# A change to a kernel

A Trainium2 kernel in Tile. Each change is traced through the code before it is run; then its result is given, and at the end why.

## The inputs

From the reference program:

~~~python
D_MODEL = 1024
BATCH = 1
SEQ = 256
DEPTH = 2
GRID_W = 64
CTX_LEN = 256
N_EVEN = (DEPTH + 1) // 2
N_ODD = DEPTH // 2
MOD_CHUNKS = 6
DN_HEADS = 4
DN_DK = 128
DN_DV = 128
DN_SHORT_CONV = 5
DN_CHUNK = 64
QK_W = DN_HEADS * DN_DK
V_W = DN_HEADS * DN_DV
QKV_W = 2 * QK_W + V_W
AB_W = 2 * 2 * DN_HEADS
Z_W = V_W
DN_W = V_W
FN_GROUPS = 4
FN_GROUP_W = 128
FN_W = FN_GROUPS * FN_GROUP_W
HYB_IN_W = QKV_W + AB_W + Z_W + FN_W
MIX_W = DN_W + FN_W
CONF_D = D_MODEL
CONF_K = 31
MOE_EXPERTS = 32
MOE_GROUPS = 8
EXPERTS_PER_GROUP = MOE_EXPERTS // MOE_GROUPS
MOE_GROUP_SCORE_K = 2
MOE_TOP_K = 2
MOE_FF = 512
NORM_EPS = 1e-6
POS_BASE = 10000.0
kernel_name = 'hybrid_deltanet_fnet_conformer_moe_dit'
_drawn_inputs = setup_inputs
def setup_inputs(seed: int = 0) -> dict:
    key = jax.random.key(seed)
    ks = jax.random.split(key, 28)
    f32 = jnp.float32
    d = D_MODEL
    def nrm(k, shape, scale):
        return jax.random.normal(k, shape, f32) * scale
    dt = jnp.exp(jax.random.uniform(ks[11], (N_EVEN, 2, DN_HEADS), f32, math.log(1e-3), math.log(1e-1)))
    return {
        'x': nrm(ks[0], (BATCH, SEQ, d), 1.0),
        'c': nrm(ks[1], (BATCH, d), 1.0),
        'ctx': nrm(ks[2], (BATCH, CTX_LEN, d), 1.0),
        'c_ctx': nrm(ks[3], (d,), 1.0),
        'ada_w': nrm(ks[4], (DEPTH, d, MOD_CHUNKS * d), 0.5 * d ** -0.5),
        'ada_b': nrm(ks[5], (DEPTH, MOD_CHUNKS * d), 0.02),
        'norm1_g': 1.0 + nrm(ks[6], (DEPTH, d), 0.05),
        'norm2_g': 1.0 + nrm(ks[7], (DEPTH, d), 0.05),
        'hyb_w_in': nrm(ks[8], (N_EVEN, d, HYB_IN_W), d ** -0.5),
        'dn_conv_w': nrm(ks[9], (N_EVEN, DN_SHORT_CONV, QKV_W), DN_SHORT_CONV ** -0.5),
        'dn_a_log': jnp.log(jax.random.uniform(ks[10], (N_EVEN, 2, DN_HEADS), f32, 1.0, 16.0)),
        'dn_dt_bias': dt + jnp.log(-jnp.expm1(-dt)),
        'dn_onorm_g': 1.0 + nrm(ks[12], (N_EVEN, DN_DV), 0.05),
        'hyb_w_out': nrm(ks[13], (N_EVEN, MIX_W, d), MIX_W ** -0.5),
        'conf_w1': nrm(ks[14], (N_ODD, d, 2 * CONF_D), d ** -0.5),
        'conf_b1': nrm(ks[15], (N_ODD, 2 * CONF_D), 0.02),
        'conf_dw_w': nrm(ks[16], (N_ODD, CONF_K, CONF_D), CONF_K ** -0.5),
        'conf_dw_b': nrm(ks[17], (N_ODD, CONF_D), 0.02),
        'conf_ln_g': 1.0 + nrm(ks[18], (N_ODD, CONF_D), 0.05),
        'conf_ln_b': nrm(ks[19], (N_ODD, CONF_D), 0.02),
        'conf_w2': nrm(ks[20], (N_ODD, CONF_D, d), CONF_D ** -0.5),
        'conf_b2': nrm(ks[21], (N_ODD, d), 0.02),
        'router_w': nrm(ks[22], (d, MOE_EXPERTS), d ** -0.5),
        'router_bias': nrm(ks[23], (MOE_EXPERTS,), 0.01),
        'moe_w_gate': nrm(ks[24], (DEPTH, MOE_EXPERTS, d, MOE_FF), d ** -0.5),
        'moe_w_up': nrm(ks[25], (DEPTH, MOE_EXPERTS, d, MOE_FF), d ** -0.5),
        'moe_w_down': nrm(ks[26], (DEPTH, MOE_EXPERTS, MOE_FF, d), MOE_FF ** -0.5),
        'final_g': 1.0 + nrm(ks[27], (d,), 0.05),
    }
def setup_inputs(seed=0):
    import zlib
    import numpy as np
    out = dict(_drawn_inputs(seed))
    spreads = {}
    factors = {'ctx': 2.998,
     'c_ctx': 4.466,
     'dn_onorm_g': 4.13,
     'conf_b1': 8.0,
     'conf_dw_b': 8.0,
     'conf_ln_g': 6.789,
     'conf_ln_b': 8.0,
     'conf_b2': 8.0}
    for name, (base, spread) in spreads.items():
        noise = np.random.default_rng([zlib.crc32(name.encode()), seed]).standard_normal(out[name].shape)
        drawn = base * np.exp(spread * noise) if base else spread * noise
        out[name] = jnp.asarray(drawn.astype(out[name].dtype))
    for name, factor in factors.items():
        out[name] = (out[name] * factor).astype(out[name].dtype)
    return out
~~~

## The kernel

This version passes the check below. Parts that the changes do not touch are left out, as marked.

~~~python
import math
from contextlib import ExitStack
import numpy as np
import concourse.bass as bass
import concourse.tile as tile
from concourse import mybir
F32 = mybir.dt.float32
I32 = mybir.dt.int32
AF = mybir.ActivationFunctionType
# ... lines 10 to 16 stand in the diff
T = 256
NH = 4
EPS = 1e-6
QSCALE = 128.0 ** -0.5
# ... lines 21 to 24 left out
def _layout(table, items):
    off = 0
    for name, n in items:
        table[name] = (off, off + n)
        off += n
    return off
LEVELS = (8, 16)
N_CM = _layout(CONST_COLS, [
    ("ident", 128), ("ones", 128), ("tlt", 128), ("slot", 128), ("fold", 128), ("sel2", 8), ("selab", 32),
    ("rank_l", 16), ("iota8", 8), ("pr", 16), ("pc", 256),
# ... lines 35 to 41 stand in the diff
    ("ada_b", 96), ("n1", 16), ("n2", 16), ("cw", 60), ("b1", 16), ("dww", 248), ("dwb", 8),
    ("lng", 8), ("lnb", 8), ("b2", 8), ("fin", 8),
])
N_ROW = _layout(ROW_COLS, [("rb", 32), ("alog", 8), ("dtb", 8), ("on", 128)])
def _consts():
    cm = np.zeros((P, N_CM), np.float32)
    cx = np.zeros((P, N_CX), np.float32)
    def put(name, a):
        c, tab = (cm, CONST_COLS) if name in CONST_COLS else (cx, MIX_COLS)
        lo, hi = tab[name]
        c[:, lo:hi] = np.asarray(a, np.float32).reshape(P, hi - lo)
    i = np.arange(P)
    r, q = i[:, None], i[None, :]
    same = (r // 64) == (q // 64)
    lt, gt, le, ge = (same & (r < q)), (same & (r > q)), (same & (r <= q)), (same & (r >= q))
    def two(f, b):
        return np.stack([f, b], 1)
# ... lines 59 to 63 left out
    put("ident", np.eye(P))
    put("lhs_d", two(gt, lt))
    put("rg_m", two(chunk(le), chunk(ge)))
    put("cum", two(le, ge))
    put("half", two(np.broadcast_to(r < 64, (P, P)), np.broadcast_to(r >= 64, (P, P))))
    put("strict", two(chunk(lt), chunk(gt)))
    put("incl", two(chunk(le), chunk(ge)) * QSCALE)
    a, b = (i % 32)[:, None], np.arange(32)[None, :]
    lev = []
    for s in LEVELS:
# ... lines 74 to 80 stand in the diff
    put("bd4", ((i % 32)[:, None] // 8) == np.arange(4)[None])
    put("tlt", r < q)
    put("ones", np.ones((P, P)))
    s2 = np.zeros((P, 8))
# ... lines 85 to 90 left out
    put("sel2", s2)
    put("selab", sab)
    t = np.arange(T)
    ang = 2 * np.pi * ((t[:, None] * t[None, :]) % T) / T
    put("cs", (np.cos(ang) / 16.0).reshape(2, P, T).transpose(1, 0, 2))
    put("ss", (np.sin(ang) / 16.0).reshape(2, P, T).transpose(1, 0, 2))
    angw = 2 * np.pi * ((i[:, None] * i[None, :]) % P) / P
    put("cw", np.cos(angw) / math.sqrt(128.0))
    put("sw", -np.sin(angw) / math.sqrt(128.0))
    put("slot", np.broadcast_to(i[None], (P, 128)))
    put("fold", (r == q % 64))
    ii, jj = np.arange(4)[:, None], np.arange(4)[None, :]
    put("rank_l", np.broadcast_to((jj < ii).reshape(1, 16), (P, 16)))
    put("iota8", np.broadcast_to(np.arange(8)[None] + 100.0, (P, 8)))
    quarter = D // 4
    omega = (1.0 / np.power(np.float32(10000.0), np.arange(quarter, dtype=np.float32) / np.float32(quarter))).astype(np.float32)
    def axis(n):
        an = np.arange(n, dtype=np.float32)[:, None] * omega[None, :]
        return np.concatenate([np.sin(an), np.cos(an)], -1)
    put("pr", axis(T // 64).T.reshape(4, P, 4).transpose(1, 0, 2))
    put("pc", axis(64).T.reshape(4, P, 64).transpose(1, 0, 2))
    return cm, cx
class Ring:
    def __init__(self, nc, plan):
        self.nc = nc
        self.plan = plan
        self.at = {}
        self.issued = 0
        self.queue = {}
        self.free = []
    def add(self, tiles):
        self.free = list(tiles) + self.free
        self.pump()
    def pump(self):
        while self.issued < len(self.plan):
            kind, src = self.plan[self.issued]
            if kind is None:
                self.nc.sync.dma_start(*src)
                self.issued += 1
                continue
            if not self.free:
                return
            t = self.free.pop(0)
            shp = list(src.shape)
            v = t if len(shp) == 2 else t.rearrange("p (a b) -> p a b", a=shp[1])
            self.nc.sync.dma_start(v, src)
            self.at[self.issued] = t
            self.queue.setdefault(kind, []).append(self.issued)
            self.issued += 1
    def can(self, kind, n):
        return len(self.queue.get(kind, ())) >= n
    def take(self, n, kind="w"):
        q = self.queue[kind]
        ids, self.queue[kind] = q[:n], q[n:]
        assert len(ids) == n
        return ids, [self.at[j] for j in ids]
    def done(self, ids):
        for i in ids:
            self.free.append(self.at.pop(i))
        self.pump()
    def state(self):
        return dict(self.at), self.issued, {k: list(v) for k, v in self.queue.items()}, list(self.free)
    def restore(self, st):
        self.at, self.issued, self.queue, self.free = dict(st[0]), st[1], {k: list(v) for k, v in st[2].items()}, list(st[3])
class Streams:
# ... lines 156 to 158 left out
    def add(self, gen, prio, ready=None):
        self.s.append([self.t if ready is None else ready, prio, len(self.s), gen])
    def run(self):
        while self.s:
            can = [x for x in self.s if x[0] <= self.t]
# ... lines 164 to 174 left out
def build(nc, tc, A, ctx, dbg=None):
    dbg = dbg or {}
    ve, se, ge, te = nc.vector, nc.scalar, nc.gpsimd, nc.tensor
    cst = ctx.enter_context(tc.tile_pool(name="cst", bufs=1))
    cm = cst.tile([P, N_CM], F32, name="cm")
    col = cst.tile([P, N_COL], F32, name="col")
    row = cst.tile([P, N_ROW], F32, name="row")
    xT = cst.tile([P, KT, T], F32, name="xT")
    cv = cst.tile([P, KT, 2], F32, name="cv")
    rw = cst.tile([P, KT, 32], F32, name="rw")
    mods = cst.tile([P, 2, 48], F32, name="mods")
    modc = cst.tile([P, 16], F32, name="modc")
    eps = cst.tile([P, 1], F32, name="eps")
    sil = cst.tile([P, KT, 62], F32, name="sil")
    cx = None
    def C(name, r=None, **kw):
        if name in CONST_COLS:
            lo, hi = CONST_COLS[name]
            v = cm[:, lo:hi]
        else:
            lo, hi = MIX_COLS[name]
            v = cx[:, lo:hi]
        return v.rearrange(r, **kw) if r else v
    def CC(name):
        lo, hi = COL_COLS[name]
        return col[:, lo:hi]
    def RR(name):
        lo, hi = ROW_COLS[name]
        return row[:, lo:hi]
    ident = C("ident")
    ones = C("ones")
    q = nc.sync
    q.dma_start(cv, A["cv"])
    q.dma_start(cm, A["cm"])
    q.dma_start(xT, A["xin"])
    q.dma_start(col, A["col"])
    ve.memset(eps, EPS)
    ge.memset(sil, 0.0)
    se.activation(sil[:, :, 30:32], cv, AF.Silu)
    def blk(ap, j):
        b = ap[:, 512 * j:512 * (j + 1)].rearrange("(k p) f -> p k f", p=P)
        return [b[:, 0:4], b[:, 4:8]]
    def rsqrt_bc(out, ps, scale):
        se.activation(out, ps, AF.Ln, bias=eps, scale=scale)
        se.activation(out, out, AF.Exp, scale=-0.5)
    def MOD(l, i):
        return mods[:, l, 8 * i:8 * i + 8]
    def wblk():
        ids, (a, b) = ring.take(2)
        va = a.rearrange("p (k f) -> p k f", k=4)
        vb = b.rearrange("p (k f) -> p k f", k=4)
        return ids, lambda k, lo, hi: (va if k < 4 else vb)[:, k % 4, lo:hi]
    def slots(name, n):
        pool = ctx.enter_context(tc.tile_pool(name=name, bufs=1, side=RIGHT, reuse_waits="tile"))
        return [pool.tile([P, 2048], F32, name=f"{name}_{i}") for i in range(n)]
    def expert_plan(l, e):
        out = []
        for w in (A["gate"], A["up"]):
            v = w[l, e].rearrange("(p k) f -> p (k f)", p=P)
            out += [v[:, 0:2048], v[:, 2048:4096]]
        for h in range(2):
            out.append(A["down"][l, e, 256 * h:256 * h + 256].rearrange("(k p) d -> p k d", p=P))
        return out
    with ExitStack() as c0:
        ma = c0.enter_context(tc.tile_pool(name="ma", bufs=1))
        h2 = c0.enter_context(tc.tile_pool(name="h2", bufs=2))
        pps = c0.enter_context(tc.tile_pool(name="pps", bufs=1, space=PSUM))
        cx = ma.tile([P, N_CX], F32, name="cx")
        wab = ma.tile([P, KT, 32], F32, name="wab")
# ... lines 244 to 266 stand in the diff
            add("w", expert_plan(0, e))
        for j in range(2):
            add("w", blk(A["conf_w1"], j) + blk(A["conf_w1"], j + 2))
        for j in range(2):
            add("w", blk(A["conf_w2"], j))
        for e in range(32):
# ... lines 273 to 278 stand in the diff
        vtm = ma.tile([P, NH, 4, 128], F32, name="vtm")
        ftm = ma.tile([P, 2, 512], F32, name="ftm")
# ... lines 281 to 311 stand in the diff
            for i in range(4):
                te.matmul(pm[:, 8 * i:8 * i + 8], sb[:, 128 * i:128 * i + 128], C("sel2"), start=True, stop=True)
            bias = CC("ada_b")[:, 0:16].rearrange("p (b i) -> p b i", i=4)
            src = pm[:, 0:32].rearrange("p (i b m) -> p b i m", i=4, m=2)
            ve.tensor_tensor(mods[:, 0, 0:16].rearrange("p (b i) -> p b i", i=4), src[:, :, :, 0], bias, op=ALU.add)
            ve.tensor_tensor(modc[:, 0:16].rearrange("p (b i) -> p b i", i=4), src[:, :, :, 1], bias, op=ALU.add)
# ... lines 318 to 343 stand in the diff
        def bt4(m, n=4):
            return m.unsqueeze(2).to_broadcast([m.shape[0], 2, n, m.shape[-1]])
        def hps(name):
            return pps.tile([P, 512], F32, name=name, tag="hd", bufs=4)
        def head(hd):
            dh = [slice(4 * d + hd, 4 * d + hd + 1) for d in range(2)]
            gv = gt_.rearrange("p t (d h) -> p d t h", d=2)[:, :, :, hd]
            bv = bt_.rearrange("p t (d h) -> p d t h", d=2)[:, :, :, hd]
            rg = h2.tile([P, 2, 4, 64], F32, name="rg", tag="A")
# ... lines 353 to 365 stand in the diff
                te.matmul(pkv[:, tt], kT[:, hd, 128 * tt:128 * tt + 128], kT[:, hd, 128 * tt:128 * tt + 128], start=True, stop=True)
            yield 1.4, 0.2
            pd = hps("pd")
            pdv = pd.rearrange("p (d t c) -> p d t c", d=2, t=4)
            for d in range(2):
                te.matmul(pd[:, 256 * d:256 * d + 256], C("lhs_d")[:, 128 * d:128 * d + 128], rg[:, d], start=True, stop=True)
# ... lines 372 to 386 stand in the diff
            ve.tensor_tensor(cmp_, C("d8").unsqueeze(1).to_broadcast([P, 8, 8]), cmp_, op=ALU.subtract)
            R = h2.tile([P, 8, 8, 8], F32, name="R", tag="A")
            ge.tensor_tensor(R, cmp_.unsqueeze(2).to_broadcast([P, 8, 8, 8]),
                             C("d8").unsqueeze(1).unsqueeze(3).to_broadcast([P, 8, 8, 8]), op=ALU.mult)
            yield 0.9, 7.0
            pA = hps("pA")
            te.matmul(pA, C("blk8"), R.rearrange("p s j c -> p (s j c)"), start=True, stop=True)
            pAv = pA.rearrange("p (d t j c) -> p d t j c", d=2, t=4, j=8)
            U8 = h2.tile([P, 2, 4, 8], F32, name="U8", tag="H")
            ve.tensor_copy(U8.rearrange("p d t c -> p (d t) c"), C("d8").unsqueeze(1).to_broadcast([P, 8, 8]))
            sub = h2.tile([P, 2, 4, 8], F32, name="sub", tag="I")
            for i in range(1, 8):
                for d in range(2):
                    c = i if d == 0 else 7 - i
                    js = slice(0, c + 1) if d == 0 else slice(c, 8)
                    ve.tensor_tensor(sub[:, d, :, js], pAv[:, d, :, js, c], U8[:, d, :, js], op=ALU.mult)
# ... lines 403 to 466 stand in the diff
                yield 0.0, 0.5
            pq = hps("pq")
            pqv = pq[:, 0:256].rearrange("p (t c) -> p t c", t=2)
            for tt in range(2):
                te.matmul(pqv[:, tt], kT[:, hd, 256 + 128 * tt:384 + 128 * tt], qT[:, hd, 128 * tt:128 * tt + 128], start=True, stop=True)
            Pm = h2.tile([P, 2, 2, 64], F32, name="Pm", tag=f"N{hd}", bufs=1)
            for hf in range(2):
                rs = slice(64 * hf, 64 * hf + 64)
                ve.tensor_tensor(Pm[rs], pqv[rs, :, rs].unsqueeze(1).to_broadcast([64, 2, 2, 64]), dI[rs], op=ALU.mult)
            yield 0.5, 0.1
            St = None
            for st in range(8):
                info = []
                for d in range(2):
                    g = st if d == 0 else ((3 - st) if st < 4 else (11 - st))
                    info.append((d, g, g // 2, slice(64 * (g % 2), 64 * (g % 2) + 64)))
                isx = st >= 4
                r_ = h2.tile([P, 128], F32, name="r_", tag=f"r{hd}", bufs=1)
                if st == 0:
                    for d, g, tt, rs in info:
                        ge.tensor_copy(r_[rs], vtm[rs, hd, tt])
                else:
                    px = hps("px")
                    for d, g, tt, rs in info:
                        te.matmul(px[rs, 0:128], kT[:, hd, 64 * g:64 * g + 64], St[:, d], start=True, stop=True)
                    for d, g, tt, rs in info:
                        ve.scalar_tensor_tensor(r_[rs], px[rs, 0:128], necg[rs, hd, st:st + 1], vtm[rs, hd, tt], op0=ALU.mult, op1=ALU.add)
                yield 0.35, 0.75
                pw = hps("pw")
# ... lines 496 to 504 stand in the diff
                So = St
                if st < 7:
# ... lines 507 to 513 stand in the diff
                        for d, g, tt, rs in info:
                            ve.scalar_tensor_tensor(Sn[:, d], St[:, d], cds[:, g % 2, tt, dh[d]], pS[:, 128 * d:128 * d + 128], op0=ALU.mult, op1=ALU.add)
                    St = Sn
                if isx:
                    po = hps("po")
                    for d, g, tt, rs in info:
                        te.matmul(po[rs, 0:128], Pm[rs, d, tt - 2, :], vn[rs], start=True, stop=True)
                    for d, g, tt, rs in info:
                        te.matmul(po[rs, 128:256], qT[:, hd, 64 * g - 256:64 * g - 192], So[:, d], start=True, stop=True)
                    o2 = h2.tile([P, 128], F32, name="o2", tag=f"o{hd}", bufs=1)
                    se.copy(o2, po[:, 0:128])
                    for d, g, tt, rs in info:
                        dst = onum[rs, tt - 2, 128 * hd:128 * hd + 128]
                        if st >= 6:
                            ge.tensor_tensor(o2[rs], o2[rs], dst, op=ALU.add)
                        ve.scalar_tensor_tensor(dst, po[rs, 128:256], qecg[rs, hd, st:st + 1], o2[rs], op0=ALU.mult, op1=ALU.add)
                yield (1.2 if isx else 0.6), 0.75
            ready.add(("o", hd))
        def bulk():
            c9 = ExitStack()
            pj = c9.enter_context(tc.tile_pool(name="pj", bufs=2))
            cid, (xc,) = ring.take(1)
            xc = xc.rearrange("p (k t) -> p k t", k=KT)
            for k in range(KT):
                xk = xT[:, k, :].rearrange("p (r c) -> p r c", c=64)
                if k < 4:
                    pos = C("pr")[:, 4 * k:4 * k + 4].unsqueeze(2).to_broadcast([P, 4, 64])
                else:
                    pos = C("pc")[:, 64 * (k - 4):64 * (k - 3)].unsqueeze(1).to_broadcast([P, 4, 64])
# ... lines 543 to 551 left out
            rsqrt_bc(rstd, ps, 1.0 / D)
            h = pj.tile([P, KT, 512], F32, name="h", bufs=1)
            for k in range(KT):
                for s in range(2):
                    sl = slice(256 * s, 256 * s + 256)
# ... lines 557 to 579 left out
            def gates_a():
                pab2 = pps.tile([P, 512], F32, name="pab2", tag="ada")
                for tt in range(4):
                    te.matmul(pab2[:, 16 * tt:16 * tt + 16], abs_[:, 128 * tt:128 * tt + 128], C("selab")[:, 0:16], start=True, stop=True)
                ab = ma.tile([P, 4, 16], F32, name="ab")
                ve.tensor_copy(ab, pab2[:, 0:64].rearrange("p (a b) -> p a b", a=4))
                ea = ma.tile([P, 8], F32, name="ea")
                sp = ma.tile([P, 4, 8], F32, name="sp")
                sp2 = ma.tile([P, 4, 8], F32, name="sp2")
                se.activation(bt_, ab[:, :, 8:16], AF.Sigmoid)
                se.activation(ea, RR("alog"), AF.Exp)
                ve.tensor_tensor(sp, ab[:, :, 0:8], RR("dtb").unsqueeze(1).to_broadcast([P, 4, 8]), op=ALU.add)
# ... lines 592 to 597 left out
                ve.scalar_tensor_tensor(gt_, sp, -1.0, ea.unsqueeze(1).to_broadcast([P, 4, 8]), op0=ALU.mult, op1=ALU.mult)
            def gates_b():
                gps = pps.tile([P, 512], F32, name="gps", tag="ada")
                cum = C("cum", "p (d c) -> p d c", d=2)
                tail = C("lhs_d", "p (d c) -> p d c", d=2)
                half = C("half", "p (d c) -> p d c", d=2)
# ... lines 604 to 606 left out
                for hf in range(2):
                    te.matmul(gps[:, 64 + 32 * hf:96 + 32 * hf], half[:, hf], gt_, start=True, stop=True)
                ecum = ma.tile([P, 2, 4, 8], F32, name="ecum")
# ... lines 610 to 617 left out
                for hf in range(2):
                    rs = slice(64 * hf, 64 * hf + 64)
                    for i in range(4):
                        ve.tensor_copy(sc4[rs, i, :, hf::2].rearrange("p h s -> p s h"), quad[rs, i, :, 0:4])
# ... lines 622 to 627 stand in the diff
                p3 = ps_.rearrange("p (s t) -> p s t", s=nseg)
                se.activation(d3, p3, AF.Copy, scale=w5[:, 2:3])
                for j in (0, 1, 3, 4):
                    o = j - 2
                    a, b = max(0, -o), 256 - max(0, o)
                    ve.scalar_tensor_tensor(d3[:, :, a:b], p3[:, :, a + o:b + o], w5[:, j:j + 1], d3[:, :, a:b], op0=ALU.mult, op1=ALU.add)
            def l2(dst, n):
                sq = pj.tile([P, 512], F32, name="sql", tag="sq")
                se.activation(sq[:, 0:n], dst, AF.Square)
                ps_ = pps.tile([P, 512], F32, name="l2ps", tag="ada")
                te.matmul(ps_[:, 0:n], ones, sq[:, 0:n], start=True, stop=True)
                rs_ = pj.tile([P, 512], F32, name="l2r", tag="rstd", bufs=1)
# ... lines 640 to 656 stand in the diff
                    gates_a()
# ... lines 658 to 667 stand in the diff
                    S.add(head(1), 1)
                vT = pj.tile([P, 512], F32, name="vT", tag="vT", bufs=1)
                conv(vT, pp, 8 + hd, 2)
                se.activation(vT, vT, AF.Silu)
                yield 8.0, 4.0
                pt = pps.tile([P, 512], F32, name="ptv", tag="bulk", bufs=3)
                for tt in range(4):
# ... lines 675 to 701 stand in the diff
            cs2, ss2 = C("cs", "p (t c) -> p t c", t=2), C("ss", "p (t c) -> p t c", t=2)
            for g in range(4):
                pf = pps.tile([P, 512], F32, name="pf", tag="bulk", bufs=3)
                for i, m in enumerate((cs2, ss2)):
# ... lines 706 to 708 left out
                se.copy(gf, pf)
                yield 1.8, 0.6
                pf2 = pps.tile([P, 512], F32, name="pf2", tag="bulk", bufs=3)
                te.matmul(pf2[:, 0:256], C("cw"), gf[:, 0:256], start=True, stop=False)
                te.matmul(pf2[:, 0:256], C("sw"), gf[:, 256:512], start=False, stop=True)
                se.copy(mix[:, 4 + g, :], pf2[:, 0:256])
# ... lines 715 to 722 stand in the diff
                first, last = kt == 4, kt == NH - 1
                for kk in range(KT):
                    w = ws[kk // 4].rearrange("p (k f) -> p k f", k=4)[:, kt % 4, 128 * (kk % 4):128 * (kk % 4) + 128]
                    te.matmul(po[kk // 2][:, 256 * (kk % 2):256 * (kk % 2) + 256], w, mix[:, kt, :],
                              start=first and kk % 2 == 0, stop=last, skip_group_check=True)
            while not ring.can("w", 2):
                yield 0.0, 1.0
            ids, ws = ring.take(2)
            for kt in range(4, 8):
                out_k(kt, ws)
                yield 3.5, 0.0
            ring.done(ids)
            while not ring.can("w", 2):
                yield 0.0, 1.0
            ids, ws = ring.take(2)
            ssq = ma.tile([P, NH, 2], F32, name="ssq_o")
            for hd in range(NH):
                while ("o", hd) not in ready:
                    yield 0.0, 0.5
                for tt in range(2):
                    osq = h2.tile([P, 128], F32, name="osq", tag=f"r{hd}", bufs=1)
                    se.activation(osq, onum[:, tt, 128 * hd:128 * hd + 128], AF.Square, accum_out=ssq[:, hd, tt:tt + 1])
# ... lines 745 to 748 left out
                yield 0.0, 2.5
                pt = hps("pto")
                for tt in range(2):
                    te.transpose(pt[:, 128 * tt:128 * tt + 128], onum[:, tt, 128 * hd:128 * hd + 128], ident)
                se.copy(mix[:, hd, :], pt[:, 0:256])
                yield 0.1, 0.5
                out_k(hd, ws)
                yield 3.5, 0.0
            ring.done(ids)
            for kk in range(KT):
                ve.scalar_tensor_tensor(xT[:, kk, :], po[kk // 2][:, 256 * (kk % 2):256 * (kk % 2) + 256], MOD(0, 2)[:, kk:kk + 1], xT[:, kk, :], op0=ALU.mult, op1=ALU.add)
            yield 0.0, 0.0
        S.add(bulk(), 9)
        S.run()
    if "x1" in dbg:
        q.dma_start(A["x1"], xT)
        return
    ring.add(slots("rb", NR2))
    def moe(l):
        with ExitStack() as c1:
            mp = c1.enter_context(tc.tile_pool(name=f"mp{l}", bufs=1))
            pg = c1.enter_context(tc.tile_pool(name=f"pg{l}", bufs=2, space=PSUM))
# ... lines 771 to 774 left out
            with ExitStack() as c2:
# ... lines 776 to 800 left out
                for tt in range(2):
                    for hk in range(2):
                        pt = pg.tile([P, 512], F32, name="ptt", tag="gu", bufs=4)
                        for k in range(4):
                            te.transpose(pt[:, 128 * k:128 * k + 128], tT[:, 4 * hk + k, 128 * tt:128 * tt + 128], ident)
                        dst = ttok[:, tt].rearrange("t (k p) -> t p k", k=8)[:, 64 * hk:64 * hk + 64, :]
# ... lines 807 to 912 left out
            def down(us, hid, y, n, first, last):
                pt = pg.tile([P, 512], F32, name="pth", tag="tr")
# ... lines 915 to 935 left out
            def group(g, n, more):
# ... lines 937 to 962 left out
                for j in range(4):
                    ids, us = ring.take(6)
# ... lines 965 to 983 left out
            for g in range(8):
                rv = nc.values_load(cnt[0:1, g:g + 1], min_val=0, max_val=256)
                st = ring.state()
# ... lines 987 to 999 left out
    with ExitStack() as c3:
        wk1 = c3.enter_context(tc.tile_pool(name="wk1", bufs=1))
        s1 = c3.enter_context(tc.tile_pool(name="s1", bufs=2))
        pc = c3.enter_context(tc.tile_pool(name="pc", bufs=4, space=PSUM))
# ... lines 1004 to 1019 left out
        b1 = CC("b1")
        for jb in range(2):
            vid, wv = wblk()
            gid, wg = wblk()
            for i in range(4):
                kt = 4 * jb + i
                pu = pc.tile([P, 512], F32, name="pu1", tag="pu")
# ... lines 1027 to 1055 left out
        for jb in range(2):
            ids, w = wblk()
            for i in range(4):
                kk = 4 * jb + i
                pu = pc.tile([P, 512], F32, name="pu1", tag="pu")
# ... lines 1061 to 1085 left out
def host_arrays(i):
# ... lines 1087 to 1104 left out
    row = np.zeros((P, N_ROW), f)
# ... lines 1106 to 1119 left out
def kernel(**inputs):
# ... lines 1121 to 1124 left out
    A = {n: nc.dram_tensor(n, a.shape, mybir.dt.from_np(a.dtype), kind="ExternalInput").ap() for n, a in arrays.items()}
    A["y"] = nc.dram_tensor("y", (P, KT, T), F32, kind="ExternalOutput").ap()
# ... lines 1127 to 1132 left out
~~~

## The check

Each version is built for the chip and then run in the instruction-level simulator with its race detector on. The run must end, and the outputs must be finite and agree with the reference within bounds. A version can fail by a data race, a semaphore race, a deadlock, NaN or inf, wrong values, a read of memory that it has not written, or a refusal by the build. The simulator fills memory that was never written with NaN and refuses most reads of bytes that still belong to an earlier tile. Tile gives a tile its slot at its first write; tiles of one tag take their slots in the order in which the code first writes them, while other ready work may be reordered; a deadlock over slots is found when the kernel is built.

## Change 1, to the kernel above

~~~diff
--- before.py
+++ after.py
@@ -10,7 +10,8 @@
 ALU = mybir.AluOpType
 PSUM = bass.MemoryType.PSUM
 RIGHT = "right"
-NR1, NRX, NR2 = 4, 3, 10
+ADA_LAT = 2.6
+NR1, NRX, NR2 = 3, 3, 10
 P = 128
 D = 1024
 KT = 8
@@ -35,7 +36,7 @@
 ])
 N_CX = _layout(MIX_COLS, [
     ("lhs_d", 256), ("rg_m", 128), ("cum", 256), ("half", 256), ("strict", 128), ("incl", 128),
-    ("lev", 64 * len(LEVELS)), ("bd8", 64), ("blk8", 128), ("d8", 8), ("bd4", 4),
+    ("lev", 256 * len(LEVELS)), ("diag", 128), ("off", 128), ("bd8", 64), ("blk8", 128), ("d8", 8), ("bd4", 4),
     ("cs", 512), ("ss", 512), ("cw", 128), ("sw", 128),
 ])
 N_COL = _layout(COL_COLS, [
@@ -74,7 +75,11 @@
         low = ((a // (2 * s)) == (b // (2 * s))) & ((a // s) % 2 == 1) & ((b // s) % 2 == 0)
         up = ((a // (2 * s)) == (b // (2 * s))) & ((a // s) % 2 == 0) & ((b // s) % 2 == 1)
         lev.append(two(low, up))
-    put("lev", np.stack(lev, 1))
+    blk = i // 32
+    own = (blk[:, None, None] == np.arange(4)[None, :, None])
+    put("lev", np.stack([np.stack([(m[:, d][:, None, :] & own).reshape(P, P) for d in range(2)], 1) for m in lev], 1))
+    put("diag", blk[:, None] == blk[None, :])
+    put("off", (blk[:, None] ^ 1) == blk[None, :])
     put("bd8", ((i % 64)[:, None] // 8) == (np.arange(64)[None] // 8))
     put("blk8", (r // 8) == (q // 8))
     put("d8", (i % 8)[:, None] == np.arange(8)[None])
@@ -244,23 +249,19 @@
         ge.memset(wab, 0.0)
         wi = A["hyb_w_in"]
         sbc = ma.tile([P, D], F32, name="sbc")
-        def adat(l, jp):
-            r0 = (0 if l == 0 else 4096) + 256 * jp
-            return A["ada_t"][r0:r0 + 256].rearrange("(j p) c -> p j c", p=P)
         plan = []
         def add(kind, units):
             plan.extend((kind, u) for u in units)
+        def blk2(ap, j):
+            return [ap[:, 512 * j + 256 * u:512 * j + 256 * u + 256].rearrange("(k p) f -> p k f", p=P) for u in range(2)]
         add("w", [A["ctxin"]])
         for j in range(4):
             add("w", blk(A["ada_a"], j))
-        add(None, [(cx, A["cx"]), (row, A["row"]), (rw, A["rw"]), (sbc, A["cbc"]),
-                   (wab[:, :, 0:16], wi[:, 1536:1552].rearrange("(k p) f -> p k f", p=P))])
-        n_ada = [(0, j) for j in range(16)] + [(1, j) for j in range(24)]
-        def add_a(n):
-            add("a", [adat(*n_ada.pop(0)) for _ in range(n)])
-        for src, n in ((blk(wi, 1), 1), (blk(wi, 2), 2), (blk(wi, 0), 5), (blk(wi[:, 2064:], 0), 6), (blk(wi[:, 1552:], 0), 26)):
+        add(None, [(sbc, A["cbc"]), (row, A["row"]), (wab[:, :, 0:16], wi[:, 1536:1552].rearrange("(k p) f -> p k f", p=P))])
+        add("w", blk2(wi, 1))
+        add(None, [(cx, A["cx"]), (rw, A["rw"])])
+        for src in (blk2(wi, 2), blk2(wi, 0), blk2(wi[:, 2064:], 0), blk2(wi[:, 1552:], 0)):
             add("w", src)
-            add_a(n)
         wo = [blk(A["hyb_w_out"], j) for j in range(2)]
         add("w", [wo[0][1], wo[1][1], wo[0][0], wo[1][0]])
         for e in range(32):
@@ -273,6 +274,8 @@
             add("w", expert_plan(1, e))
         ring = Ring(nc, plan)
         ring.add(slots("ra", NR1))
+        (at,) = slots("rc", 1)
+        aring = Ring(nc, [("a", A["ada_t"][128 * j:128 * j + 128]) for j in range(80)])
         S = Streams()
         kT = ma.tile([P, NH, 512], F32, name="kT")
         qT = ma.tile([P, NH, 256], F32, name="qT")
@@ -281,31 +284,27 @@
         ztm = ma.tile([P, 2, 512], F32, name="ztm")
         onum = ma.tile([P, 2, 512], F32, name="onum")
         mix = ma.tile([P, KT, 256], F32, name="mix")
-        kzb = [ma.tile([P, 2, 4, 128], F32, name=f"kz{i}") for i in range(NH)]
-        for i in range(NH):
-            ge.memset(kzb[i][64:128, 0], 0.0)
-            ge.memset(kzb[i][0:64, 1], 0.0)
+        ktm = ma.tile([P, NH, 4, 128], F32, name="ktm")
         Ub = [ma.tile([P, 8, 64], F32, name=f"Ub{i}") for i in range(NH)]
-        for i in range(NH):
-            ge.memset(Ub[i], 0.0)
         gt_ = ma.tile([P, 4, 8], F32, name="gt_")
         bt_ = ma.tile([P, 4, 8], F32, name="bt_")
         quad = ma.tile([P, 4, 4, 8], F32, name="quad")
         cds = ma.tile([P, 2, 4, 8], F32, name="cds")
         sc4 = ma.tile([P, 4, NH, 8], F32, name="sc4")
         bp, necg, btl, qecg = (sc4[:, i] for i in range(4))
+        btlm = ma.tile([P, NH, 8, 2], F32, name="btlm")
         ready = set()
         def ada_first(pool):
             pa = pps.tile([P, 512], F32, name="pa", tag="ada")
             for bi in range(4):
-                ids, w = wblk()
                 for r in range(2):
+                    ids, (w,) = ring.take(1)
+                    w = w.rearrange("p (k f) -> p k f", k=4)
                     for g in range(4):
-                        k = 2 * g + r
-                        te.matmul(pa[32 * g:32 * g + 32, :], sil[:, k, 30 - 2 * bi:62 - 2 * bi], w(k, 0, 512),
+                        te.matmul(pa[32 * g:32 * g + 32, :], sil[:, 4 * r + g, 30 - 2 * bi:62 - 2 * bi], w[:, g],
                                   start=(bi == 0 and r == 0), stop=(bi == 3 and r == 1))
-                ring.done(ids)
-                yield 2.0, 0.0
+                    ring.done(ids)
+                    yield 1.0, 1.9
             sb = pool.tile([P, 512], F32, name="adasb", tag="rstd", bufs=1)
             se.copy(sb, pa)
             pm = pps.tile([P, 512], F32, name="pm", tag="ada")
@@ -318,26 +317,22 @@
             yield 1.2, 0.5
         def ada_rest():
             se.activation(sbc, sbc, AF.Silu)
-            for n in range(40):
-                while not ring.can("a", 1):
-                    yield 0.0, 1.0
-                l, jp = (0, n) if n < 16 else (1, n - 16)
-                ids, (w,) = ring.take(1, "a")
-                for i in range(2):
-                    j = (16 if l == 0 else 0) + 2 * jp + i
-                    if n % 3 == 2:
-                        pr = w[:, D * i:D * i + D]
-                        ge.tensor_tensor(pr, w[:, D * i:D * i + D], sbc, op=ALU.mult)
-                        se.activation(pr, pr, AF.Copy, accum_out=mods[:, l, j:j + 1])
-                    else:
-                        jk = w[:, D * i:D * i + D]
-                        ve.scalar_tensor_tensor(jk, w[:, D * i:D * i + D], 1.0, sbc, op0=ALU.mult, op1=ALU.mult, accum_out=mods[:, l, j:j + 1])
-                ring.done(ids)
-                yield 0.0, 4.0
-            ve.tensor_tensor(mods[:, 0, 16:48], mods[:, 0, 16:48], CC("ada_b")[:, 16:48], op=ALU.add)
+            aring.add([at[:, 0:1024], at[:, 1024:2048]])
+            for n in range(80):
+                l, j = (0, 16 + n) if n < 32 else (1, n - 32)
+                ids, (w,) = aring.take(1, "a")
+                if n % 3 == 2:
+                    ge.tensor_tensor(w, w, sbc, op=ALU.mult)
+                    se.activation(w, w, AF.Copy, accum_out=mods[:, l, j:j + 1])
+                else:
+                    ve.scalar_tensor_tensor(w, w, 1.0, sbc, op0=ALU.mult, op1=ALU.mult, accum_out=mods[:, l, j:j + 1])
+                aring.done(ids)
+                if n == 7:
+                    ve.tensor_tensor(mods[:, 0, 16:24], mods[:, 0, 16:24], CC("ada_b")[:, 16:24], op=ALU.add)
+                yield 0.0, ADA_LAT
+            ve.tensor_tensor(mods[:, 0, 24:48], mods[:, 0, 24:48], CC("ada_b")[:, 24:48], op=ALU.add)
             ve.tensor_tensor(mods[:, 1], mods[:, 1], CC("ada_b")[:, 48:96], op=ALU.add)
-            ready.add("mods")
-        lev = C("lev", "p (l d c) -> p l d c", l=len(LEVELS), d=2)
+        lev = C("lev", "p (l d b c) -> p l d b c", l=len(LEVELS), d=2, b=4)
         rgm = C("rg_m", "p (d c) -> p d c", d=2)
         stm = C("strict", "p (d c) -> p d c", d=2)
         icm = C("incl", "p (d c) -> p d c", d=2)
@@ -353,13 +348,11 @@
             ge.tensor_tensor(rg, gv.unsqueeze(3).to_broadcast([P, 2, 4, 64]), bt4(rgm), op=ALU.mult)
             mb = h2.tile([P, 2, 4, 64], F32, name="mb", tag="B")
             ge.tensor_tensor(mb, bv.unsqueeze(3).to_broadcast([P, 2, 4, 64]), bt4(stm), op=ALU.mult)
-            kz = kzb[hd]
+            kz = ktm[:, hd]
             pt = hps("ptk")
             for tt in range(4):
                 te.transpose(pt[:, 128 * tt:128 * tt + 128], kT[:, hd, 128 * tt:128 * tt + 128], ident)
-            for hf in range(2):
-                rs = slice(64 * hf, 64 * hf + 64)
-                se.copy(kz[rs, hf], pt[rs, :].rearrange("p (a b) -> p a b", a=4))
+            se.copy(kz, pt.rearrange("p (a b) -> p a b", a=4))
             pk = hps("pk")
             pkv = pk.rearrange("p (t c) -> p t c", t=4)
             for tt in range(4):
@@ -372,15 +365,14 @@
             dec = h2.tile([P, 2, 4, 64], F32, name="dec", tag="C")
             se.activation(dec, pdv, AF.Exp)
             dI = h2.tile([P, 2, 2, 64], F32, name="dI", tag=f"D{hd}", bufs=1)
-            dS = h2.tile([P, 2, 4, 64], F32, name="dS", tag="E")
-            ge.tensor_tensor(dS, dec, mb, op=ALU.mult)
+            AT = mb
+            ge.tensor_tensor(AT, dec, mb, op=ALU.mult)
             ge.tensor_tensor(dI, dec[:, :, 2:4], bt4(icm, 2), op=ALU.mult)
-            AT = h2.tile([P, 2, 4, 64], F32, name="AT", tag="F")
             for hf in range(2):
                 rs = slice(64 * hf, 64 * hf + 64)
-                ve.tensor_tensor(AT[rs], pkv[rs, :, rs].unsqueeze(1).to_broadcast([64, 2, 4, 64]), dS[rs], op=ALU.mult)
+                ve.tensor_tensor(AT[rs], pkv[rs, :, rs].unsqueeze(1).to_broadcast([64, 2, 4, 64]), AT[rs], op=ALU.mult)
             A8 = AT.rearrange("p d t c -> p (d t) c")
-            tmp = h2.tile([P, 8, 64], F32, name="tmp", tag="B")
+            tmp = h2.tile([P, 8, 64], F32, name="tmp", tag="C")
             ge.tensor_tensor(tmp, A8, C("bd8").unsqueeze(1).to_broadcast([P, 8, 64]), op=ALU.mult)
             cmp_ = h2.tile([P, 8, 8], F32, name="cmp_", tag="G")
             ve.tensor_reduce(cmp_, tmp.rearrange("p s (b c) -> p s c b", b=8), axis=mybir.AxisListType.X, op=ALU.add)
@@ -403,64 +395,58 @@
                     ve.tensor_reduce(U8[:, d, :, c], sub[:, d, :, js], axis=mybir.AxisListType.X, op=ALU.add)
             Uc = h2.tile([P, 8, 32], F32, name="Uc", tag="J")
             Tc = h2.tile([P, 8, 32], F32, name="Tc", tag="K")
-            Vc = h2.tile([P, 8, 32], F32, name="Vc", tag="L")
+            while "inv" in ready:
+                yield 0.0, 0.2
+            ready.add("inv")
+            Ad = h2.tile([P, 8, 2, 64], F32, name="Ad", tag="X", bufs=1)
+            Ao = h2.tile([P, 8, 2, 64], F32, name="Ao", tag="Y", bufs=1)
+            for dst, m in ((Ad, "diag"), (Ao, "off")):
+                ge.tensor_tensor(dst, A8.unsqueeze(2).to_broadcast([P, 8, 2, 64]),
+                                 C(m, "p (h c) -> p h c", h=2).unsqueeze(1).to_broadcast([P, 8, 2, 64]), op=ALU.mult)
+            Vx = h2.tile([P, 8, 4, 32], F32, name="Vx", tag="Z", bufs=1)
             ve.tensor_tensor(Uc.rearrange("p s (b c) -> p s b c", b=4),
                              U8.rearrange("p d t c -> p (d t) c").unsqueeze(2).to_broadcast([P, 8, 4, 8]),
                              C("bd4").unsqueeze(1).unsqueeze(3).to_broadcast([P, 8, 4, 8]), op=ALU.mult)
             ve.transpose(Tc.rearrange("p s c -> p (s c)"), Uc.rearrange("p s c -> p (s c)"))
             yield 0.9, 4.5
+            def wide(name):
+                return hps(name)[:, 0:256].rearrange("p (s c) -> p s c", s=8)
             for li in range(len(LEVELS)):
-                pv = hps("pv")
-                pvv = pv[:, 0:256].rearrange("p (s c) -> p s c", s=8)
+                pv = wide("pv")
                 for st in range(8):
-                    for b in range(4):
-                        rs = slice(32 * b, 32 * b + 32)
-                        cs_ = slice(32 * (b % 2), 32 * (b % 2) + 32)
-                        te.matmul(pvv[rs, st], A8[rs, st, cs_], Tc[rs, st, :], start=True, stop=True)
-                ve.tensor_tensor(Vc.rearrange("p (d t) c -> p d t c", d=2), pvv.rearrange("p (d t) c -> p d t c", d=2),
-                                 bt4(lev[:, li]), op=ALU.mult)
-                yield 2.3, 0.6
-                pu = hps("pu")
-                puv = pu[:, 0:256].rearrange("p (s c) -> p s c", s=8)
+                    te.matmul(pv[:, st], Ad[:, st], Tc[:, st], start=True, stop=True)
+                for d in range(2):
+                    ve.tensor_tensor(Vx[:, 4 * d:4 * d + 4], pv[:, 4 * d:4 * d + 4].unsqueeze(2).to_broadcast([P, 4, 4, 32]),
+                                     lev[:, li, d].unsqueeze(1).to_broadcast([P, 4, 4, 32]), op=ALU.mult)
+                yield 0.6, 1.3
+                pu = wide("pu")
                 for st in range(8):
-                    for b in range(4):
-                        rs = slice(32 * b, 32 * b + 32)
-                        te.matmul(puv[rs, st], Vc[rs, st, :], Uc[rs, st, :], start=True, stop=True)
-                ve.tensor_tensor(Uc, Uc, puv, op=ALU.subtract)
+                    te.matmul(pu[:, st], Vx[:, st], Uc[:, st], start=True, stop=True)
+                ve.tensor_tensor(Uc, Uc, pu, op=ALU.subtract)
                 ve.transpose(Tc.rearrange("p s c -> p (s c)"), Uc.rearrange("p s c -> p (s c)"))
-                yield 2.3, 0.9
-            def pair(s, hf):
-                b0, b1 = 2 * hf, 2 * hf + 1
-                return (b0, b1) if s < 4 else (b1, b0)
+                yield 0.6, 0.9
             U = Ub[hd]
             for b in range(4):
                 rs = slice(32 * b, 32 * b + 32)
                 ge.tensor_copy(U[rs, :, 32 * (b % 2):32 * (b % 2) + 32], Uc[rs])
-            pv = hps("pv")
-            pvv = pv[:, 0:256].rearrange("p (s c) -> p s c", s=8)
+            pv = wide("pv")
             for st in range(8):
-                for hf in range(2):
-                    b0, b1 = pair(st, hf)
-                    r0, r1 = slice(32 * b0, 32 * b0 + 32), slice(32 * b1, 32 * b1 + 32)
-                    te.matmul(pvv[r1, st], A8[r0, st, 32 * (b1 % 2):32 * (b1 % 2) + 32], Tc[r0, st, :], start=True, stop=True)
+                te.matmul(pv[:, st], Ao[:, st], Tc[:, st], start=True, stop=True)
+            ve.tensor_tensor(Vx, pv.unsqueeze(2).to_broadcast([P, 8, 4, 32]),
+                             C("off", "p (b c) -> p b c", b=4).unsqueeze(1).to_broadcast([P, 8, 4, 32]), op=ALU.mult)
+            yield 0.6, 1.3
+            pu = wide("pu")
+            for st in range(8):
+                te.matmul(pu[:, st], Vx[:, st], Uc[:, st], start=True, stop=True)
             for b in range(4):
                 rs = slice(32 * b, 32 * b + 32)
-                ds = slice(0, 4) if b % 2 == 1 else slice(4, 8)
-                ve.tensor_copy(Vc[rs, ds, :], pvv[rs, ds, :])
-            yield 1.2, 0.7
-            pu = hps("pu")
-            puv = pu[:, 0:256].rearrange("p (s c) -> p s c", s=8)
-            for st in range(8):
-                for hf in range(2):
-                    b0, b1 = pair(st, hf)
-                    r0, r1 = slice(32 * b0, 32 * b0 + 32), slice(32 * b1, 32 * b1 + 32)
-                    te.matmul(puv[r0, st], Vc[r1, st, :], Uc[r1, st, :], start=True, stop=True)
-            for b in range(4):
-                rs = slice(32 * b, 32 * b + 32)
-                ds = slice(0, 4) if b % 2 == 0 else slice(4, 8)
                 o = 32 * (1 - b % 2)
-                ve.tensor_scalar(U[rs, ds, o:o + 32], puv[rs, ds, :], -1.0, None, op0=ALU.mult)
-            yield 1.2, 0.8
+                if b < 2:
+                    ve.tensor_scalar(U[rs, :, o:o + 32], pu[rs], -1.0, None, op0=ALU.mult)
+                else:
+                    se.activation(U[rs, :, o:o + 32], pu[rs], AF.Copy, scale=-1.0)
+            yield 0.6, 0.8
+            ready.remove("inv")
             if hd + 2 < NH:
                 S.add(head(hd + 2), hd + 2)
             while ("q", hd) not in ready or ("v", hd) not in ready:
@@ -496,9 +482,10 @@
                 for d, g, tt, rs in info:
                     te.matmul(pw[rs, 0:128], U[rs, 4 * d + tt, :], r_[rs], start=True, stop=True)
                 vn = h2.tile([P, 128], F32, name="vn", tag=f"vn{hd}", bufs=1)
-                vt2 = h2.tile([P, 128], F32, name="vt2", tag=f"vt{hd}", bufs=1)
+                vt2 = h2.tile([P, 2, 128], F32, name="vt2", tag=f"vt{hd}", bufs=1)
                 if st < 7:
-                    ve.tensor_scalar(vt2, pw[:, 0:128], btl[:, hd, st:st + 1], None, op0=ALU.mult)
+                    ve.tensor_scalar(vt2[:, 0], pw[:, 0:128], btlm[:, hd, st, 0:1], None, op0=ALU.mult)
+                    se.activation(vt2[:, 1], pw[:, 0:128], AF.Copy, scale=btlm[:, hd, st, 1:2])
                 if isx:
                     se.activation(vn, pw[:, 0:128], AF.Copy, scale=bp[:, hd, st:st + 1])
                 yield 0.35, 0.5
@@ -507,7 +494,7 @@
                     pS = hps("pS")
                     Sn = h2.tile([P, 2, 128], F32, name="Sn", tag=f"S{hd}")
                     for d, g, tt, rs in info:
-                        te.matmul(pS[:, 128 * d:128 * d + 128], kz[:, g % 2, tt], vt2, start=True, stop=True)
+                        te.matmul(pS[:, 128 * d:128 * d + 128], kz[:, tt], vt2[:, d], start=True, stop=True)
                     if st == 0:
                         se.copy(Sn, pS[:, 0:256].rearrange("p (d c) -> p d c", d=2))
                     else:
@@ -622,6 +609,9 @@
                         for tp in range(2):
                             s0_ = 2 * (1 - tp) + (1 - hf)
                             ve.tensor_copy(sc4[rs, i, :, s0_:s0_ + 5:4].rearrange("p h s -> p s h"), quad[rs, i, tp::2, 4:8])
+                for e in range(2):
+                    for d in range(2):
+                        ve.tensor_scalar(btlm[:, :, e::2, d], btl[:, :, e::2], half[:, e ^ d, 0:1], None, op0=ALU.mult)
             def conv(dst, ps_, tile_i, nseg):
                 w5 = CC("cw").rearrange("p (j m) -> p j m", j=5)[:, :, tile_i]
                 d3 = dst.rearrange("p (s t) -> p s t", s=nseg)
@@ -640,17 +630,22 @@
                 rsqrt_bc(rs_[:, 0:n], ps_[:, 0:n], 1.0)
                 ve.tensor_tensor(dst, dst, rs_[:, 0:n], op=ALU.mult)
             def wnext():
-                while not ring.can("w", 2):
+                while not ring.can("w", 1):
                     yield 0.0, 1.0
-                return wblk()
+                ids, (w,) = ring.take(1)
+                return ids, w.rearrange("p (k f) -> p k f", k=KT)
             def proj_head(w, hd, n):
                 pp = pps.tile([P, 512], F32, name="pp", tag="bulk", bufs=3)
+                o = 128 * (hd % 2)
                 for k in range(KT):
-                    te.matmul(pp[:, 0:n], w(k, 128 * hd, 128 * hd + 128), h[:, k, 512 - n:512], start=k == 0, stop=k == KT - 1)
+                    te.matmul(pp[:, 0:n], w[:, k, o:o + 128], h[:, k, 512 - n:512], start=k == 0, stop=k == KT - 1)
                 return pp
-            ids, w = yield from wnext()
             for hd in range(NH):
+                if hd % 2 == 0:
+                    ids, w = yield from wnext()
                 pp = proj_head(w, hd, 512)
+                if hd % 2 == 1:
+                    ring.done(ids)
                 conv(kT[:, hd], pp, 4 + hd, 2)
                 se.activation(kT[:, hd], kT[:, hd], AF.Silu)
                 if hd == 0:
@@ -658,10 +653,12 @@
                 if hd == 1:
                     gates_b()
                 yield 7.0, 0.0
-            ring.done(ids)
-            ids, w = yield from wnext()
             for hd in range(NH):
+                if hd % 2 == 0:
+                    ids, w = yield from wnext()
                 pp = proj_head(w, hd, 512)
+                if hd % 2 == 1:
+                    ring.done(ids)
                 l2(kT[:, hd], 512)
                 if hd == 1:
                     S.add(head(0), 0)
@@ -675,27 +672,29 @@
                     te.transpose(pt[:, 128 * tt:128 * tt + 128], vT[:, 128 * tt:128 * tt + 128], ident)
                 se.copy(vtm[:, hd], pt.rearrange("p (a b) -> p a b", a=4))
                 ready.add(("v", hd))
-            ring.done(ids)
-            ids, w = yield from wnext()
             for hd in range(NH):
+                if hd % 2 == 0:
+                    ids, w = yield from wnext()
                 pp = proj_head(w, hd, 256)
+                if hd % 2 == 1:
+                    ring.done(ids)
                 conv(qT[:, hd], pp[:, 0:256], hd, 1)
                 se.activation(qT[:, hd], qT[:, hd], AF.Silu)
                 yield 3.5, 0.0
-            ring.done(ids)
             for hd in range(NH):
                 l2(qT[:, hd], 256)
                 ready.add(("q", hd))
             yield 2.0, 0.0
             for dst, fn in ((ftm, AF.Copy), (ztm, AF.Silu)):
-                ids, w = yield from wnext()
-                for tt in range(2):
+                for u in range(2):
+                    ids, w = yield from wnext()
                     pp = pps.tile([P, 512], F32, name="pp", tag="bulk", bufs=3)
-                    for k in range(KT):
-                        te.matmul(pp, h[:, k, 256 + 128 * tt:384 + 128 * tt], w(k, 0, 512), start=k == 0, stop=k == KT - 1)
-                    se.activation(dst[:, tt], pp, fn)
-                    yield 7.0, 0.0
-                ring.done(ids)
+                    for tt in range(2):
+                        for k in range(KT):
+                            te.matmul(pp[:, 256 * tt:256 * tt + 256], h[:, k, 256 + 128 * tt:384 + 128 * tt], w[:, k], start=k == 0, stop=k == KT - 1)
+                        yield 3.5, 0.0
+                    se.activation(dst[:, :, 256 * u:256 * u + 256], pp.rearrange("p (t f) -> p t f", t=2), fn)
+                    ring.done(ids)
             for tt in range(2):
                 zz = ztm[:, tt].rearrange("p (h c) -> p h c", h=NH)
                 ge.tensor_tensor(zz, zz, RR("on").unsqueeze(1).to_broadcast([P, NH, 128]), op=ALU.mult)
@@ -715,8 +714,6 @@
                 yield 0.9, 0.0
             c9.close()
             ring.add(slots("rx", NRX))
-            while "mods" not in ready:
-                yield 0.0, 1.0
             po = [pps.tile([P, 512], F32, name=f"po{i}", tag="bulk", bufs=3) for i in range(3)]
             po.append(pps.tile([P, 512], F32, name="po3", tag="ada"))
             def out_k(kt, ws):
~~~

### Trace

1. Hunks in order.
- Constants: `ADA_LAT`; `NR1` 4 to 3.
- `cx`: `lev` grows to 512 columns; new `diag`, `off`.
- Plan: `blk2` units [P,8,256], one slot each; the "a" units leave `ring`; the loads of `cx`, `rw` move later.
- New pool `rc` with one tile `at`; `aring` over 80 units [128,1024].
- `kzb` and all memsets of `kzb`, `Ub` go; new `ktm`, `btlm`.
- `ada_first`: one slot per step, `sil` index `4*r+g`.
- `ada_rest`: two views of `at`, bias split at n == 7, `ready.add("mods")` removed.
- `head`: `AT = mb` (tag B), `tmp` to tag C, new tags X, Y, Z under the flag "inv", full-array matmuls, `U` written whole, `vt2` [P,2,128].
- `gates_b` writes `btlm`. Projections use half blocks. The wait on "mods" is removed.

2. `ada_first`. `blk` yields `b[:, 0:4]`, `b[:, 4:8]`, so unit r, index g holds k = 4r+g, matching `sil[:, 4 * r + g]`. Each g is its own quadrant of `pa`, started at bi = r = 0. With three slots, `take(1)` then `done` issues the next unit, so the queue holds one at every take. After the eighth `done`, `pump` has passed the `None` entry and issued both `blk2(wi, 1)` units.

3. Moved `cx` load. In the plan it follows the second `blk2(wi, 1)` unit, so `pump` traces it at the eighth `done` of `ada_first` at the latest. Its first readers are `gates_b` (`cum`, `half`), traced within the k projection at hd 1, and `head`, traced after the k projection, which needs `ada_first`'s result. The load precedes them.

4. Projections. `blk2` gives columns 512j+256u onward as "(k p) f -> p k f"; `Ring.pump` views the slot with a = 8, and `wnext` with k = KT. Head hd uses unit hd//2 at `o = 128 * (hd % 2)`: hd 3 reads columns 256+128, the old 384. For `ftm`/`ztm`, `pp[:, 256*tt:...]` holds two groups in one bank. The PSUM page of the Trainium skill says a first matmul clears bits, not data; group tt = 0 ends at k = 7 before tt = 1 starts, so both sums stand when the activation reads [P,2,256].

5. Who writes `mods` before it is read? Unit n covers rows 128n; the old mapping was r0 = 256jp + 128i, layer 1 from row 4096 = unit 32, j = n-32. It agrees. The line that adds `ada_rest` to `S` is left out, as are the scheduler's clock lines. The removed wait guarded `MOD(0, 2)` = columns 16:24, read at the end of `bulk`. These are written at n = 0..7 and biased at n == 7, about 8 x 2.6 = 21 latency units after the start. `bulk` yields more than 28+32+14+28 = 102 units after its first projection before that read. `S.run()` runs while streams remain, so columns 24:48 and layer 1 are traced before `moe`. The margin is wide provided the stream starts early.

6. `aring` on one tile. `aring.add` issues units 0 and 1 into the two halves of `at`; `done` at n issues n+2 into the half just used; n = 79 issues nothing. The sources are 2-D, so `v = t`. Each DMA is traced after the in-place op on the same bytes of the same tile, a write-after-write on `at` that Tile tracks. `sbc` is loaded in the first `None` entry, with Silu ahead of the loop.

7. Tags under two interleaved heads. Tag B now has one tile per head, living until `Ad`/`Ao` are formed; head hd+2 is added only after hd leaves the "inv" section, so two slots suffice. Tag C: `dec` and `tmp` are traced with no yield between, giving dec0, tmp0, dec1, tmp1. `dec` is released after GpSimd's `AT` and `dI`; `tmp` after the reduce into `cmp_`. dec1 needs only earlier work. X, Y, Z (bufs=1): head 1 writes them after `ready.remove("inv")`, when every reader from head 0 is already traced. PSUM tag hd: `pk` and `pd` live together, two per head, four slots; every `pv`/`pu` reader is traced before the next yield. No cycle appears.

8. In-place `AT`. GpSimd writes dec*mb over `mb`, element for element; VectorE then multiplies `pkv[rs, :, rs]` by `AT[rs]`, one PSUM input and one SBUF input on the same partitions. Same product as old `dS`.

9. Level matmuls. `Ad[p, st, h, c]` = A8[p, st, c] * diag[p, 64h+c], nonzero when m//32 = p//32 with m = 64h+c. For block b, c runs over 32(b%2).., the old `cs_`. So `pv[m]` sums over block b only: old result. `lev` is laid out (l, d, b, c) with `own` selecting b = p//32, so `Vx[p, st]` is block diagonal and `pu[m]` equals the old per-block product. Sizes: 2x2x128 = 512. The stationary operands `Ad[:, st]`, `Vx[:, st]` are contiguous 128 columns passed with two free dims; the old code passed `rg[:, d]` so only as the moving operand, and the Trainium skill does not say more on this form.

10. Off-diagonal step. `Ao` keeps m//32 = (p//32)^1: the output block b1 contracts over b0 = b1^1 with columns 32(b1%2), as before. The new code computes both directions for every st. For d = 0, `strict` is `lt`, so A8[p, c] is zero for p in the odd block and c in the even one; the extra direction gives exact zeros, all masks and data finite. `Vx = pv * off` then gives `pu[b0]` = Vc[b1]^T Uc[b1].

11. Removed `Ub` memset: does any byte of `U` stay unwritten? For each b, GpSimd writes columns 32(b%2).. and the negated copy writes o = 32(1-b%2).., all 8 st. Both halves of 64 columns on 128 partitions are covered; the formerly zero blocks get zeros. VectorE reads `pu` quadrants 0,1, ScalarE 2,3, and Tile orders same-bank pairs of two engines within a tensor.

12. Removed `kzb` masks. Old: `kz[:, g%2]` zeroed the other half. New: `vt2[:, d]` is masked. Forward g%2 = st%2; backward (3-st) or (11-st) has parity 1 - st%2. So half = e ^ d with e = st%2, and `half[:, e ^ d, 0:1]` is r<64 for 0. `btlm` is fully written over e, d in `gates_b` (k loop, hd 1), before `head(0)` is added. `pw` is written on both halves each step, so no NaN meets a zero. `ktm[:, hd]` is written whole by `se.copy`. Both DVE SBUF operands start at partition 0.

13. SBUF per partition. `cx` +640 columns = +2560 B; `kzb` 16384 to `ktm` 8192 = -8192; `btlm` +256; tags E, F -4096 each, L -2048; X, Y, Z +12288; `vt` +2048; `ra` -8192, `rc` +8192. Net -1280 B in the mixer phase. Later, right-side slots stay 3+1+3+10 = 17; the ring holds 16 for takes of 6. PSUM tags are unchanged.

14. Weighing. No printed line shows a certain fault. Remaining risks in order: a refusal of the two-free-dim stationary operands or the 4-D broadcasts at build; then the unguarded `MOD(0, 2)` read, which depends on the unseen start of `ada_rest`. The riskiest new access is the read of `U[rs, 4 * d + tt, :]` without memset, closed by the writes to `U[rs, :, o:o + 32]` over all st. The version is expected to pass.

Verdict before the run: it passes the check (chance of passing: 77 in 100).

### Result

The version passed the check.

## Why change 1 passed

A near version failed with a data race:

~~~text
PsumBankConflict: PSUM bank conflict (core 0): PE WRITE(pS_945) and the earlier PE WRITE(pS_945) both use PSUM bank 7, partitions 0-31, and nothing orders them: the earlier instruction is PE instruction #304 and engine PE is only synchronized with PE instructions through #287. PSUM collision: two Tensor Engine matmuls from different row tiles (stationary operands at SBUF partitions 0 and 64, tiling mode 64x128) write the same PSUM bank quadrant (partitions 0-127 and 0-127) without ordering. The PE array runs different row tiles of one tiling mode concurrently; on trn2 this is NRT error 1004 (PSUM_COLLISION) at 4 or more fp32 columns per matmul and silently wrong sums at 1-2 columns.
[cut]
~~~

From that version to this one:

~~~diff
--- before.py
+++ after.py
@@ -293,4 +293,5 @@
         sc4 = ma.tile([P, 4, NH, 8], F32, name="sc4")
         bp, necg, btl, qecg = (sc4[:, i] for i in range(4))
+        btlm = ma.tile([P, NH, 8, 2], F32, name="btlm")
         ready = set()
         def ada_first(pool):
@@ -482,7 +483,8 @@
                     te.matmul(pw[rs, 0:128], U[rs, 4 * d + tt, :], r_[rs], start=True, stop=True)
                 vn = h2.tile([P, 128], F32, name="vn", tag=f"vn{hd}", bufs=1)
-                vt2 = h2.tile([P, 128], F32, name="vt2", tag=f"vt{hd}", bufs=1)
+                vt2 = h2.tile([P, 2, 128], F32, name="vt2", tag=f"vt{hd}", bufs=1)
                 if st < 7:
-                    ve.tensor_scalar(vt2, pw[:, 0:128], btl[:, hd, st:st + 1], None, op0=ALU.mult)
+                    ve.tensor_scalar(vt2[:, 0], pw[:, 0:128], btlm[:, hd, st, 0:1], None, op0=ALU.mult)
+                    se.activation(vt2[:, 1], pw[:, 0:128], AF.Copy, scale=btlm[:, hd, st, 1:2])
                 if isx:
                     se.activation(vn, pw[:, 0:128], AF.Copy, scale=bp[:, hd, st:st + 1])
@@ -493,5 +495,5 @@
                     Sn = h2.tile([P, 2, 128], F32, name="Sn", tag=f"S{hd}")
                     for d, g, tt, rs in info:
-                        te.matmul(pS[:, 128 * d:128 * d + 128], kz[rs, tt], vt2[rs], start=True, stop=True)
+                        te.matmul(pS[:, 128 * d:128 * d + 128], kz[:, tt], vt2[:, d], start=True, stop=True)
                     if st == 0:
                         se.copy(Sn, pS[:, 0:256].rearrange("p (d c) -> p d c", d=2))
@@ -608,4 +610,7 @@
                             s0_ = 2 * (1 - tp) + (1 - hf)
                             ve.tensor_copy(sc4[rs, i, :, s0_:s0_ + 5:4].rearrange("p h s -> p s h"), quad[rs, i, tp::2, 4:8])
+                for e in range(2):
+                    for d in range(2):
+                        ve.tensor_scalar(btlm[:, :, e::2, d], btl[:, :, e::2], half[:, e ^ d, 0:1], None, op0=ALU.mult)
             def conv(dst, ps_, tile_i, nseg):
                 w5 = CC("cw").rearrange("p (j m) -> p j m", j=5)[:, :, tile_i]
~~~

The weakest place is the state update into `pS` after the zero-padded `kzb` gave way to the unmasked `ktm`. The obvious replacement, `kz[rs, tt]` against `vt2[rs]`, contracts over 64 partitions. The two directions always have opposite parity of `g`, so one stationary operand starts at partition 0 and the other at 64, while both write partitions 0-127 of the one bank of `pS`. The near version's message names this pair: two writes to `pS_945`, bank 7, row tiles at partitions 0 and 64. The rule is in the message and in the Trainium skill, "PSUM — Partial Sum Buffer": different row tiles may not write one bank and quadrant at once, and doing so was measured to raise error 1004. The two agree.

The line that holds is `te.matmul(pS[:, 128 * d:128 * d + 128], kz[:, tt], vt2[:, d], ...)`: both matmuls use all 128 rows, so no second row tile exists. The values stay right because `btlm` carries `half[:, e ^ d, 0:1]`, which zeroes the other chunk's rows in `vt2[:, d]`. The original kernel was protected the same way by `kz[:, g % 2, tt]`. The `pw` matmuls and the first pair into `po` use two row tiles but write disjoint halves `rs`; the second pair into `po` contracts over all 128 rows. The pass comes from the simulator; a chip run was not run.

The trace in hindsight. Step 12 decided the values: it checked the parity `e ^ d` and the full write of `btlm`. It did not name the row-tile collision in `pS` that the 128-row form avoids, and step 14 ranked the read of `U` as riskiest instead. Two counts are loose: in step 2 the queue holds at least two units at each take, not one, and in step 6 the `done` at n = 78 issues nothing either. The sums of 102 units and -1280 B recount correctly. Step 5 rested on the left-out start of `ada_rest` and the scheduler's clock; step 3's claim that the k projection follows `ada_first` also rested on left-out lines. The result settles the conclusions of both, that `MOD(0, 2)` and `cx` are written before they are read, and the doubt in step 9: the build accepts `Ad[:, st]` and `Vx[:, st]`, contiguous 128 columns passed with two free dims, as stationary operands.

To carry over. When zero padding on a matmul operand is removed or moved, check whether the matmuls now contract over partition halves starting at 0 and 64 while writing the same PSUM bank and quadrants; full 128-row operands with a mask, or separate PSUM tiles, avoid that pair.
